# A change to a kernel

A Trainium2 kernel in Tile. Each change is traced through the code before it is run; then its result is given, and at the end why.

## The inputs

From the reference program:

~~~python
D_MODEL = 1024
BATCH = 1
SEQ = 1024
DEPTH = 1
DEC_BATCH = 8
DEC_SEQ = 1
PAST_LEN = 8192
PAGE_SIZE = 128
N_M_HEADS = 4
M_HEAD_DIM = D_MODEL // N_M_HEADS
M_WIDTH = N_M_HEADS * M_HEAD_DIM
CHUNK = 64
POOL_WINDOWS = (2, 4, 8, 16)
N_POOL_GROUPS = len(POOL_WINDOWS)
POOL_GROUP_DIM = D_MODEL // N_POOL_GROUPS
POOL_WIDTH = N_POOL_GROUPS * POOL_GROUP_DIM
POOL_BUF = max(POOL_WINDOWS) - 1
N_MEM = 256
N_X_HEADS = 4
X_HEAD_DIM = D_MODEL // N_X_HEADS
X_WIDTH = N_X_HEADS * X_HEAD_DIM
D_FF = ((8 * D_MODEL // 3 + 127) // 128) * 128
CONV_WIDTH = 3
N_BRANCH = 3
ALPHA = (2.0 * DEPTH) ** 0.25
BETA = (8.0 * DEPTH) ** -0.25
LN_EPS = 1e-5
NEG = -1e30
IN_SPLITS = (M_WIDTH, M_WIDTH, M_WIDTH, M_WIDTH, N_M_HEADS, N_M_HEADS, POOL_WIDTH, X_WIDTH, N_BRANCH * D_MODEL)
IN_WIDTH = sum(IN_SPLITS)
IN_OFFSETS = tuple(int(v) for v in np.cumsum(IN_SPLITS)[:-1])
F_GATE_OFF = 4 * M_WIDTH + N_M_HEADS
kernel_name = "hybrid_mlstm_pool_memxattn_step"
~~~

The reference program's inputs, by name, type and shape:

~~~text
x_prompt: float32 [1, 1024, 1024]
mem_prompt: float32 [1, 256, 1024]
x_sample: float32 [8, 1, 1024]
cache_mem_k: float32 [1, 8, 256, 4, 256]
cache_mem_v: float32 [1, 8, 256, 4, 256]
state_C: float32 [1, 8, 4, 256, 256]
state_n: float32 [1, 8, 4, 256]
state_m: float32 [1, 8, 4]
state_pool: float32 [1, 8, 15, 1024]
state_conv: float32 [1, 8, 2, 5632]
ln_in_g: float32 [1024]
ln_in_b: float32 [1024]
w_in: float32 [1, 1024, 9224]
b_in: float32 [1, 9224]
mh_g: float32 [1, 1024]
w_m_out: float32 [1, 1024, 1024]
w_pool: float32 [1, 4, 256, 256]
pool_scale: float32 [1, 1024]
w_mem_kv: float32 [1, 1024, 2048]
w_x_out: float32 [1, 1024, 1024]
w_o: float32 [1, 1024, 1024]
ln1_g: float32 [1, 1024]
ln1_b: float32 [1, 1024]
w_up: float32 [1, 1024, 5632]
conv_w: float32 [1, 3, 5632]
conv_b: float32 [1, 5632]
w_down: float32 [1, 2816, 1024]
ln2_g: float32 [1, 1024]
ln2_b: float32 [1, 1024]
~~~

## The kernel

This version passes the check below. Parts that the changes do not touch are left out, as marked.

~~~python
from contextlib import ExitStack
import concourse.bass as bass
import concourse.tile as tile
from concourse import mybir
from concourse.masks import make_identity
from concourse._compat import with_exitstack
F32 = mybir.dt.float32
F32R = mybir.dt.float32r
AF = mybir.ActivationFunctionType
OP = mybir.AluOpType
AX = mybir.AxisListType
D = 1024
# ... lines 13 to 70 left out
        while any(self.step(i) is not None for i in range(len(self.lanes))):
            pass
class Split:
    def __init__(self, src, nk, w):
        self.src, self.nk, self.w, self.raw, self.hi, self.pool, self.tile = src, nk, w, None, None, False, None
        self.early = False
class Unit:
    def __init__(self, split, col, nk, mov, evac, chunks=CHUNKS, m=128, ratio=1.0, before=None,
                 ahead=None, after=None, need=None):
        self.split, self.col, self.nk, self.mov, self.evac = split, col, nk, mov, evac
        self.chunks, self.m, self.ratio = chunks, m, ratio
        self.before, self.ahead, self.after, self.need = before, ahead, after, need
        self.wide = False
@with_exitstack
def tile_hybrid_step(ctx: ExitStack, tc: tile.TileContext, x_prompt, mem_prompt, x_sample, cache_mem_k,
# ... lines 86 to 98 left out
    pp = ctx.enter_context(tc.tile_pool(name="psum", bufs=1, space=bass.MemoryType.PSUM))
# ... lines 100 to 110 left out
    def raw_f(t):
        return t.bitcast(F32)
# ... lines 113 to 120 left out
    nc.scalar.activation(warm, ident[:, 0:1], AF.Copy)
# ... lines 122 to 134 left out
    def load(s):
        t = H("raw")[:, :1024] if s.early else wp.tile([128, 1024], F32, tag="w", name=nm("raw"))
        s.raw = t[:, :s.nk * s.w].rearrange("p (k c) -> p k c", k=s.nk)
        nc.sync.dma_start(s.raw, s.src)
    def split_part(s, k):
# ... lines 140 to 144 left out
        nc.scalar.activation(s.hi[:, ks], s.raw[:, ks], AF.Copy)
        (nc.gpsimd if s.pool else nc.vector).tensor_sub(s.lo[:, ks], s.raw[:, ks], raw_f(s.hi[:, ks]))
    def run_units(first_loads):
# ... lines 148 to 154 left out
        split = part = free = 0
        clock = last = space = 0.0
        def load_more(first=0):
            while len(here) < len(order):
                n = len(here)
                s = order[n]
                if n < first or n < min(split + 2, free + NW + 1) or s.early and n < split + EARLY:
                    load(s)
# ... lines 163 to 165 left out
        def tick(us, force=False):
            nonlocal split, part, clock, last
# ... lines 168 to 173 left out
            split_part(order[split], part)
            part += 1
            if part == PARTS:
                split, part = split + 1, 0
# ... lines 178 to 251 left out
    def load_rows():
        for dst, src, n in ((0, b_in[0, :4096], 32), (32, b_in[0, OFF_U:], 40), (72, mh_g[0], 8),
                            (80, pool_scale[0], 8), (88, ln_in_g, 8), (96, ln_in_b, 8), (104, ln1_g[0], 8),
                            (112, ln1_b[0], 8)):
            nc.sync.dma_start(rowsA[dst:dst + n], as_rows(src))
    def load_rest():
        for s in "BC":
            rows[s] = hp.tile([128, 128], F32, tag="h", name=f"rows{s}")
        for dst, t, src in ((0, rows["B"], conv_w[0, 0]), (44, rows["B"], conv_w[0, 1]), (0, rows["C"], conv_w[0, 2]),
                            (44, rows["C"], conv_b[0])):
            nc.sync.dma_start(t[dst:dst + 44], as_rows(src))
# ... lines 263 to 299 left out
    def normalise(out, src, mv, rs, n):
        nc.vector.tensor_scalar(out, src, mv[:n, 0:1], rs[:n], op0=OP.subtract, op1=OP.mult)
# ... lines 302 to 305 left out
    def to_features(rows, c0, n, g0, b0, wait, per=1, spill=None):
        for f in range(8):
# ... lines 308 to 315 left out
            if b0 == LIB:
                nc.scalar.activation(xhi[:, f, c0:c0 + n], tmp[:, :n], AF.Copy)
            else:
                nc.vector.tensor_copy(xhi[:, f, c0:c0 + n], tmp[:, :n])
            nc.vector.tensor_sub(xlo[:, f, c0:c0 + n], tmp[:, :n], raw_f(xhi[:, f, c0:c0 + n]))
# ... lines 321 to 355 left out
    def GX(s, bufs=4):
# ... lines 357 to 361 left out
    def mem_transposes():
        for k in range(8):
# ... lines 364 to 367 left out
            nc.scalar.activation(a, p[:, :256], AF.Copy)
            nc.vector.tensor_sub(b, p[:, :256], raw_f(a))
# ... lines 370 to 374 left out
    def kv_unit(j, split, col):
        f = j % 8
        def evac(ci, c0, n, p):
# ... lines 378 to 380 left out
            nc.scalar.activation(t, p[:, :256], AF.Copy)
        return Unit(split, col, 8, mov_mem, evac, chunks=((0, 256),))
# ... lines 383 to 402 left out
    for j, (s, c) in enumerate(weight_pairs(w_mem_kv[0], 0, 2048)):
# ... lines 404 to 406 left out
        if j == 0:
            def first():
# ... lines 409 to 412 left out
            u.before = first
        if j == 1:
            def second():
# ... lines 416 to 418 left out
            u.before = second
# ... lines 420 to 439 left out
    def gate_prepare():
        w = H("gatew", F32R)[:, :800].rearrange("p (k c) -> p k c", k=8)
        GateSplit.hi = w
        nc.vector.memset(raw_f(w), 0.0)
        for i, o in ((0, 0), (4, 32)):
            nc.vector.tensor_copy(w[:, :, o:o + 4], wg[:, :, i:i + 4])
            nc.vector.tensor_sub(w[:, :, 64 + o:68 + o], wg[:, :, i:i + 4], raw_f(w[:, :, o:o + 4]))
# ... lines 447 to 531 left out
    def head_unit(h, what, kt, split, col):
        f = {"q": 0, "k": 8, "v": 16, "o": 24}[what] + 2 * h + kt
        qi = "qkvo".index(what)
        def evac(ci, c0, n, p):
# ... lines 536 to 540 left out
            elif what == "k":
                nc.scalar.activation(t[:, c0:c0 + n], p[:, :n], AF.Identity, bias=kbias[:, f - 8:f - 7],
                                     scale=1.0 / 16.0)
            elif what == "v":
# ... lines 545 to 556 left out
    def halves(hi, lo, src, scale=None):
        if scale is None:
            nc.scalar.activation(hi, src, AF.Copy)
            nc.vector.tensor_sub(lo, src, raw_f(hi))
        else:
            nc.scalar.activation(hi, src, AF.Copy, scale=scale)
            nc.vector.scalar_tensor_tensor(lo, src, scale, raw_f(hi), op0=OP.mult, op1=OP.subtract)
    def product(out, w, x, first=True, last=True):
        (wh, wl), (xh, xl) = w, x
        nc.tensor.matmul(out, lhsT=wh, rhs=xh, start=first, stop=False)
        nc.tensor.matmul(out, lhsT=wh, rhs=xl, start=False, stop=False)
        nc.tensor.matmul(out, lhsT=wl, rhs=xh, start=False, stop=last)
    def g_mlstm(h):
        Q, K, V, O = ([heads[h, w, k] for k in range(2)] for w in "qkvo")
# ... lines 571 to 579 left out
        def A(c):
# ... lines 581 to 584 left out
            for k in range(2):
                nc.tensor.transpose(p1[:, 256 + k * 128:256 + (k + 1) * 128], V[k][:, sl], ident)
# ... lines 587 to 594 left out
            nc.gpsimd.memset(raw_f(v1[0][:, 256:258]), 1.0)
            nc.gpsimd.memset(raw_f(v1[1][:, 256:258]), 0.0)
# ... lines 597 to 606 left out
            if c:
                for k in range(2):
                    t = K1(dt=F32R)
                    nc.vector.tensor_copy(t[:, :128], Q[k][:, sl])
                    nc.vector.tensor_sub(t[:, 128:], Q[k][:, sl], raw_f(t[:, :128]))
# ... lines 612 to 614 left out
        def B(c):
# ... lines 616 to 632 left out
            if c:
                nc.scalar.activation(hc[:, :257], pn[:, :257], AF.Copy)
# ... lines 635 to 649 left out
        def Cc(c):
# ... lines 651 to 658 left out
            for i in range(2):
                nc.sync.dma_start(hnD[i][h, :, :, c * 128:(c + 1) * 128].rearrange("k p t -> p k t"), raw_f(t[i]))
# ... lines 661 to 680 left out
    def g_sample_mlstm():
        yield 4.0
        sr = H("srows")[0:32, :1024].rearrange("p (q d) -> p q d", q=4)
        for q2 in range(2):
# ... lines 685 to 689 left out
            nc.scalar.activation(sr[:, 2 * q2:2 * q2 + 2], p[0:32, :].rearrange("p (q d) -> p q d", q=2), AF.Copy)
# ... lines 691 to 744 left out
        for j in range(16):
# ... lines 746 to 757 left out
            for i in range(2):
                x = 8 * h + r + 4 * i
                for k in range(2):
                    t = K1()
                    nc.scalar.activation(t, vb[j // 2][:, 2 * i + r % 2], AF.Copy, scale=kwT[:, k, x:x + 1])
# ... lines 763 to 766 left out
            if r == 3:
                for i in range(2):
                    t = K1(4)
                    nc.scalar.activation(t, pq[64 * i + 32:64 * i + 36, :256], AF.Copy)
# ... lines 771 to 787 left out
        for h in range(4):
            for k in range(2):
                g = colA[:, MH + 2 * h + k:MH + 2 * h + k + 1]
                src = p[:, k * 32 + h * 8:k * 32 + (h + 1) * 8]
                a = sh[:, 0, k, h * 8:(h + 1) * 8]
                b = sh[:, 1, k, h * 8:(h + 1) * 8]
                halves(a, b, src, g)
        for i in range(2):
            for k in range(2):
                nc.sync.dma_start(hnD[i][:, k, :, T:].rearrange("h p b -> p h b"),
                                  raw_f(sh[:, i, k]).rearrange("p (h b) -> p h b", h=4))
# ... lines 799 to 812 left out
    def g_xattn(h):
# ... lines 814 to 820 left out
        def split_q(i):
            for k in range(2):
# ... lines 823 to 825 left out
                nc.vector.tensor_sub(t[:, 128:], q, raw_f(t[:, :128]))
# ... lines 827 to 880 left out
    def g_sample_xattn(h):
# ... lines 882 to 892 left out
        tiles = []
        def load(src, j):
            t = H("ck")[:, :1024].rearrange("p (b m d) -> p b m d", b=2, m=2)
            for i in range(2):
                nc.sync.dma_start(t[:, i], src[0, j + 4 * i, :, h].rearrange("(m p) d -> p m d", p=128))
            tiles.append(t)
        load(cache_mem_k, 0)
        load(cache_mem_k, 1)
        yield 10.0
        sc = sp.tile([128, 2, 8], F32, tag="sc", name=nm("sc"))
        for j in range(4):
            load(cache_mem_k, j + 2) if j < 2 else load(cache_mem_v, j - 2)
# ... lines 905 to 931 left out
        for j in range(4):
            if j < 2:
                load(cache_mem_v, j + 2)
# ... lines 935 to 942 left out
        for i in range(2):
            t = K1(4)
            nc.scalar.activation(t, po[64 * i + 32:64 * i + 36, :256], AF.Copy)
# ... lines 946 to 952 left out
        for k in range(2):
            a, b = OT[h][k]
            nc.vector.tensor_copy(a[:, T:], p[:, k * 8:k * 8 + 8])
            nc.vector.tensor_sub(b[:, T:], p[:, k * 8:k * 8 + 8], raw_f(a[:, T:]))
# ... lines 957 to 982 left out
    def xo1_unit(f, split, col):
        def evac(ci, c0, n, p):
            t = chunk_tile()
            nc.scalar.activation(t[:, :n], p[:, :n], AF.Copy)
# ... lines 987 to 1000 left out
        return Unit(split, col, 4, mov_o(2), evac, ahead=ahead, before=lambda: open_gate(2, f))
# ... lines 1002 to 1038 left out
    def load_hn(k):
        HN[k] = [H(f"hn{k}{p}", F32R) for p in "hl"]
        for i in range(2):
            nc.sync.dma_start(raw_f(HN[k][i]), hnD[i][k // 2, k % 2])
# ... lines 1043 to 1057 left out
        return Unit(split, col, 8, mov_hn, evac, ahead=ahead, before=lambda: open_gate(0, f))
# ... lines 1059 to 1092 left out
    def u_unit(f, split, col):
# ... lines 1094 to 1104 left out
        def pooled(u):
# ... lines 1106 to 1129 left out
            nc.scalar.activation(DT[f][0], d, AF.Copy)
            nc.vector.tensor_sub(DT[f][1], d, raw_f(DT[f][0]))
# ... lines 1132 to 1137 left out
    def po_unit(f, split, col):
# ... lines 1139 to 1152 left out
        def mixed(y, g, cs, last):
            (nc.vector if f == 7 else nc.gpsimd).tensor_add(y, y, g)
            yield
            nc.scalar.activation(MH_[f][:, cs], y, AF.Copy)
            nc.vector.tensor_sub(ML_[f][:, cs], y, raw_f(MH_[f][:, cs]))
# ... lines 1158 to 1200 left out
        return Unit(split, col, 8, mov_mix, evac, chunks=(chunk,), ahead=ahead)
# ... lines 1202 to 1227 left out
    def few_to_features(rows):
# ... lines 1229 to 1238 left out
        nc.vector.tensor_sub(xlo[:, :, T:], tmp, raw_f(xhi[:, :, T:]))
# ... lines 1240 to 1243 left out
        tiles = [t for t in tiles if t < 8]
        yield from to_features([(XN[t], 128) for t in tiles], tiles[0] * 128, len(tiles) * 128, L1G, L1B, 1.5,
                               spill=x1D)
        ready.append(f"ln1{tiles[-1]}")
    wo = {}
    for i, (chunk, tiles) in enumerate(PASSES):
# ... lines 1250 to 1256 left out
        on(units[-1], "after", lambda t=tiles, i=i, c0=chunk[0]: (side.add(0, f"rows1{i}", g_rows1(c0, t)),
                                                             side.add(1, f"ln1{i}", g_ln1(t))))
# ... lines 1259 to 1290 left out
    def g_conv(j, isb, rw):
# ... lines 1292 to 1298 left out
        nc.scalar.activation(tl[:, 2 * isb + j % 2, :], rw[:, T - 2:], AF.Copy)
# ... lines 1300 to 1316 left out
    def kept_rows(j):
# ... lines 1318 to 1322 left out
        nc.scalar.activation(o, q[0:10, :], AF.Copy)
# ... lines 1324 to 1327 left out
    def up_unit(j, isb, split, col):
        box = {}
        def evac(ci, c0, n, p):
# ... lines 1331 to 1333 left out
            nc.scalar.activation(box["r"][:, c0:c0 + n], p[:, :n], AF.Copy)
# ... lines 1335 to 1348 left out
    wq, made = [], {"load": 0, "key": 0, "obj": 0, "step": 0, "live": 0, "hold": 0}
    slots = []
    TX = {}
    class Weights:
        def __init__(self, src, steps=(0,)):
            self.src, self.w, self.f, self.steps = src, {}, {}, steps
            self.sums, self.small = 0, False
    def wf_tile(n=512):
        return place["wf"].tile([128, HT], F32, tag="wf", name=nm("wf"))[:, :n]
    def load_weights():
        while made["load"] < len(wq) and made["live"] + made["hold"] < NWF - 2:
            o = wq[made["load"]]
            key = tuple(o.src)[made["key"]]
            o.f[key] = wf_tile(o.src[key].shape[1] * 128)
            nc.sync.dma_start(o.f[key].rearrange("p (k c) -> p k c", c=128), o.src[key])
            made["live"] += 1
            made["key"] += 1
            if made["key"] == len(o.src):
                made["key"] = 0
                made["load"] += 1
    def sum_weights(o, n):
        f, add = o.f, nc.vector.tensor_add
        while o.sums < n:
            if made["obj"] == made["load"]:
                return False
            if o.sums == 0:
                f[5] = wf_tile()
                add(f[5], f[21], f[4])
            elif o.sums == 1:
                f[6] = wf_tile()
                add(f[6], f[5], f[1])
            else:
                add(f[21], f[1], f[21])
                f[7] = f.pop(21)
            o.sums += 1
        return True
    def prepare():
        if made["obj"] == len(wq) or not (slots or wq[made["obj"]].small):
            return False
        o = wq[made["obj"]]
        key = o.steps[made["step"]]
        if len(o.src) > 1:
            if not sum_weights(o, {1: 1, 2: 2}.get(key, 3)):
                return False
            if key == 3:
                nc.vector.tensor_add(o.f[2], o.f[2], o.f[6])
                o.f[3] = o.f[2]
        elif key not in o.f:
            return False
        src = o.f[key]
        n = src.shape[1]
        if o.small:
            slot = None
            t = place["wf"].tile([128, HT], F32R, tag="wf", name=nm("whs"))
            hi, lo = t[:, :n], t[:, n:2 * n]
            made["hold"] += 1
        else:
            slot = slots.pop(0)
            t = wp.tile([128, 1024], F32R, tag="w", name=nm("whl")) if slot == "w" else H("whl", F32R)
            hi, lo = t[:, :n], t[:, 512:512 + n]
        nc.scalar.activation(hi, src, AF.Copy)
        nc.vector.tensor_sub(lo, src, raw_f(hi))
        o.w[key] = [x.rearrange("p (k c) -> p k c", c=128) for x in (hi, lo)] + [slot]
        for k in {6: (1,), 7: (7,), 5: (5,), 3: (2, 3, 6), 4: (4,), 0: (0,)}.get(key, ()):
            o.f.pop(k)
        made["live"] -= key in (6, 7, 3, 4, 0)
        made["step"] += 1
        if made["step"] == len(o.steps):
            made["step"] = 0
            made["obj"] += 1
        load_weights()
        return True
    def ready_weights(o, key):
        while key not in o.w:
            if not prepare():
                assert False, (key, slots, made)
    def release(o, key):
        if o.small:
            made["hold"] -= 1
        else:
            slots.append(o.w[key][2])
    def x_part(m, k, s):
        if m in (6, 7, 4):
            a, b = part(m, 0, k), part(m, 1, k)
            return a[:, s * HB:(s + 1) * HB], b[:, s * HB:(s + 1) * HB]
        kk, c0 = {1: (0, 0), 2: (4, 0), 3: (4, HT), 5: (0, HT)}[m]
        c0 += s * HB
        return xhi[:, kk + k, c0:c0 + HB], xlo[:, kk + k, c0:c0 + HB]
    def open_ffn():
        wait_for("ln11")
        ph.close()
        for name in ("wf", "st"):
            place[name] = ph.enter_context(tc.tile_pool(name=f"ffn_{name}", reuse_waits="tile",
                                                        bufs=NWF if name == "wf" else 2))
        slots[:] = ["x", "x"]
        made["live"] = 6
        side.add(0, "parts", g_parts())
        side.add(1, "first", g_first())
    N1 = []
    def part(m, p, k):
        return TX[m][p][k // 2][:, k % 2 * HT:(k % 2 + 1) * HT]
    def g_parts():
        TX.update({m: [[H("tx", F32R)] for _ in range(2)] for m in (6, 7, 4)})
        V = nc.vector
        quarters = {}
        def load_half(k, a):
            h = H("xq") if k % 2 else None
            for b in range(2):
                x = h[:, b * HT:(b + 1) * HT] if k % 2 else wf_tile(HT)
                nc.sync.dma_start(x, x1D[k + 4 * a][:, b * HT:(b + 1) * HT])
                quarters.setdefault(k, []).append(x)
# ... lines 1460 to 1469 stand in the diff
        load_weights()
        yield 3.0
        for k in range(4):
            x11, x12, x21, x22 = quarters.pop(k)
            if k == 2:
                for m in (6, 7, 4):
                    for p in range(2):
                        TX[m][p].append(H("tx", F32R))
            n1 = wf_tile(HT) if k % 2 else x12
# ... lines 1479 to 1499 stand in the diff
        k = last_part.k
        h, l = xhi[:, k, HT:], xlo[:, k, HT:]
        nc.scalar.activation(h, N1[k], AF.Copy)
        nc.vector.tensor_sub(l, N1[k], raw_f(h))
        made["live"] -= 1
        last_part.k += 1
    last_part.k = 0
    def g_first():
        yield 12.0
        n = 0
        while not made.get("open"):
            o = wq[0]
            if prepare():
                yield 1.5
            elif made["load"] and o.sums < 3 and sum_weights(o, o.sums + 1):
                yield 1.5
            else:
                load_weights()
                yield 1.0
    on(units[n0 + 5], "before", open_ffn)
    on(units[-2], "before", lambda: slots.extend("ww"))
    on(units[-1], "before", lambda: slots.extend("www"))
    class Pair:
        def __init__(self, j):
            self.j = j
            a, b = j * 128, FF + j * 128
            q = lambda k, c: w_up[0, k * 512:(k + 1) * 512, c:c + 128].rearrange("(k p) c -> p k c", p=128)
            a11, a12, a21, a22 = q(0, a), q(1, a), q(0, b), q(1, b)
            self.w = Weights({1: a11, 21: a21, 4: a22, 2: a12}, SEQ)
            self.out = None
            wq.append(self.w)
    def small(s):
        return place["st"].tile([128, HB], F32, tag=s, bufs=2 if s == "u2" else 1, name=nm(s))
    class Half:
        def __init__(self, u, s):
            self.u, self.s = u, s
            self.c1, self.c2 = slice(s * HB, (s + 1) * HB), slice(HT + s * HB, HT + (s + 1) * HB)
            self.bank = {}
        def rows(self, i):
            if self.u.out is None:
                self.u.out = [R("hup"), R("hup")]
            return self.u.out[i]
        def product(self, m):
            u = self.u
            ready_weights(u.w, m)
            onto = {6: 1, 5: 1, 3: 1, 4: 7}.get(m)
            if onto is None:
                self.bank[m] = pp.tile([128, 512], F32, tag="d", bufs=3, name=nm("pd")) if m == 1 else PS("pd")
            p = self.bank[onto or m][:, :HB]
            wh, wl = u.w.w[m][:2]
            for k in range(4):
                xh, xl = x_part(m, k, self.s)
                for n, (a, b) in enumerate(((wh, xh), (wh, xl), (wl, xh))):
                    nc.tensor.matmul(p, lhsT=a[:, k], rhs=b, start=onto is None and k + n == 0,
                                     stop=k == 3 and n == 2, skip_group_check=onto is not None)
            if self.s:
                release(u.w, m)
            if m in (1, 6, 5):
                t = small({1: "t1", 6: "u2", 5: "v"}[m])
                nc.scalar.activation(t, p, AF.Copy)
                setattr(self, f"s{m}", t)
            elif m == 2:
                nc.vector.tensor_add(self.rows(0)[:, self.c1], p, self.s1)
            elif m == 3:
                nc.scalar.activation(self.rows(0)[:, self.c2], p, AF.Copy)
            elif m == 4:
                nc.vector.scalar_tensor_tensor(self.rows(1)[:, self.c1], p, -1.0, self.s6, op0=OP.mult, op1=OP.subtract)
        def c22(self):
            nc.vector.scalar_tensor_tensor(self.rows(1)[:, self.c2], self.bank[7][:, :HB], -1.0, self.s5, op0=OP.mult,
                                           op1=OP.subtract)
    def conv_pair(j, out):
        if j % 2 == 0:
            TL[j // 2] = sp.tile([128, 4, 10], F32, tag="tl", bufs=2, name=nm("tl"))
        tl = TL[j // 2]
        c = {}
        def begin(i):
            ft = j + NFF * i
            c[i] = R("cv")
            nc.scalar.activation(c[i], out[i], AF.Identity, bias=colB[:, 132 + ft:133 + ft],
                                 scale=colB[:, 88 + ft:89 + ft])
            nc.scalar.activation(tl[:, 2 * i + j % 2, :], out[i][:, T - 2:], AF.Copy)
# ... lines 1581 to 1605 left out
        before = None
# ... lines 1607 to 1645 left out
    def stage_split(gi, k, c0, c1):
        kk = (gi % 2) * 4 + k
        nc.scalar.activation(xhi[:, kk, c0:c1], stage[gi][k][:, c0:c1], AF.Copy)
        nc.vector.tensor_sub(xlo[:, kk, c0:c1], stage[gi][k][:, c0:c1], raw_f(xhi[:, kk, c0:c1]))
    piece = {}
    todo = [(k, b) for b in range(2) for k in range(4)]
    def early_stage(i, m):
# ... lines 1653 to 1658 left out
        def place_piece(k, b):
            c = slice(b * HT, (b + 1) * HT)
            nc.scalar.activation(xhi[:, k, c], piece[k, b], AF.Copy)
            nc.vector.tensor_sub(xlo[:, k, c], piece.pop((k, b)), raw_f(xhi[:, k, c]))
# ... lines 1663 to 1668 left out
        elif i == 2:
# ... lines 1670 to 1816 left out
    for i, (chunk, tiles) in enumerate(PASSES):
# ... lines 1818 to 1872 left out
~~~

## The check

Each version is built for the chip and then run in the instruction-level simulator with its race detector on. The run must end, and the outputs must be finite and agree with the reference within bounds. A version can fail by a data race, a semaphore race, a deadlock, NaN or inf, wrong values, a read of memory that it has not written, or a refusal by the build. The simulator fills memory that was never written with NaN and refuses most reads of bytes that still belong to an earlier tile. Tile gives a tile its slot at its first write; tiles of one tag take their slots in the order in which the code first writes them, while other ready work may be reordered; a deadlock over slots is found when the kernel is built.

## Change 1, to the kernel above

~~~diff
--- before.py
+++ after.py
@@ -1460,10 +1460,14 @@
         def load(k):
             load_half(k, 0)
             load_half(k, 1)
-        def split(m, k, src):
-            h, l = part(m, 0, k), part(m, 1, k)
-            nc.scalar.activation(h, src, AF.Copy)
-            V.tensor_sub(l, src, raw_f(h))
+        first, second = [], []
+        def split(*sums):
+            for m, k, src in second:
+                V.tensor_sub(part(m, 1, k), src, raw_f(part(m, 0, k)))
+            for m, k, src in first:
+                nc.scalar.activation(part(m, 0, k), src, AF.Copy)
+            second[:] = first
+            first[:] = sums
         load(0)
         load(1)
         yield 6.0
@@ -1479,21 +1483,23 @@
             V.tensor_sub(x22, x22, x12)
             V.tensor_sub(n1, x11, x12)
             N1.append(n1)
-            yield 1.0
-            split(7, k, x22)
+            split((7, k, x22))
+            if k == 1:
+                load_half(2, 0)
+            yield 1.5
             V.scalar_tensor_tensor(x11, x22, -1.0, x11, op0=OP.mult, op1=OP.subtract)
-            yield 1.2
-            split(6, k, x11)
-            if k == 0:
-                load_half(2, 0)
+            split((6, k, x11))
+            yield 1.5
+            if k == 1:
+                load_half(2, 1)
+            elif k == 2:
+                load(3)
             V.scalar_tensor_tensor(x21, x11, -1.0, x21, op0=OP.mult, op1=OP.subtract)
-            yield 1.2
-            split(4, k, x21)
-            if k == 0:
-                load_half(2, 1)
-            elif k == 1:
-                load(3)
-            yield 1.2
+            split((4, k, x21))
+            yield 1.5
+        split()
+        yield 0.8
+        split()
         made["live"] -= 2
         load_weights()
     def last_part():
~~~

### Trace

1. The diff, hunk by hunk.
- Hunk 1: `split(m, k, src)` becomes `split(*sums)` with two lists, `first` and `second`. It touches the `part(...)` views of the "tx" tiles and the sources held in "wf" and "xq" tiles.
- Hunk 2, top: `split((7, k, x22))`. `load_half(2, 0)` moves from k == 0 to k == 1, and the yields change.
- Hunk 2, middle: `load_half(2, 1)` moves from k == 0 to k == 1. `load(3)` moves from the end of k == 1 to the middle of k == 2.
- Hunk 2, end: two empty `split()` calls drain the lists before `made["live"] -= 2`.
No PSUM bank, hand semaphore or tile shape changes.

2. Does every sum get both instructions, high part before low? Each call emits subs for `second`, then copies for `first`, then runs `second[:] = first` and `first[:] = sums`.
- Call 1 (7,0): nothing emitted; first = [(7,0)].
- Call 2 (6,0): copy (7,0); second = [(7,0)].
- Call 3 (4,0): sub (7,0), copy (6,0).
- Call 4 (7,1): sub (6,0), copy (4,0).
- Call 5 (6,1): sub (4,0), copy (7,1).
- Call 6 (4,1): sub (7,1), copy (6,1).
- Call 7 (7,2): sub (6,1), copy (4,1).
- Call 8 (6,2): sub (4,1), copy (7,2).
- Call 9 (4,2): sub (7,2), copy (6,2).
- Call 10 (7,3): sub (6,2), copy (4,2).
- Call 11 (6,3): sub (4,2), copy (7,3).
- Call 12 (4,3): sub (7,3), copy (6,3), leaving second = [(6,3)] and first = [(4,3)].
- First `split()`: sub (6,3), copy (4,3). Second `split()`: sub (4,3).
All twelve sums receive a copy followed one call later by a sub. The slice assignments copy rather than alias, so `first[:] = sums` does not disturb `second`.

3. Is a source altered between its sum and its delayed reads? `x22` is written by `V.tensor_sub(x22, x22, x12)` and afterwards only read, by the `x11` operation and by copy and sub (7,k). `x11` is rewritten by the line just before `split((6, k, x11))`; later it is only read, by the `x21` operation and by copy and sub (6,k). `x21` is rewritten just before `split((4, k, x21))` and not again. `n1 = x12` for even k overwrites `x12`, which is never a split source. For k == 2 the names are rebound, but the lists hold the old views. The values agree with the old order.

4. Does a delayed `part` look up the right tile? `part` uses `TX[m][p][k // 2]`. The delayed sums (6,1) and (4,1), emitted at calls 7 and 8, carry k = 1, giving index 0. Index 1 is first needed at call 8 for copy (7,2), after the k == 2 block appended six tiles. The lookups are sound.

5. Are the quarters complete and in order when popped? `load_half(2, 0)` appends x1D[2], both halves; `load_half(2, 1)` appends x1D[6], both halves. Both run inside k == 1, so `quarters.pop(2)` yields x11, x12, x21, x22 as before. `load(3)` runs inside k == 2, before `quarters.pop(3)`. The DRAM source x1D is not touched by this generator, and `wait_for("ln11")` in `open_ffn` precedes it all. The old placement in k == 0 fed the same pops.

6. Does the later load exceed the six "wf" tiles reserved by `made["live"] = 6`? Live tiles are counted in code order.
- After `load(0)`: 4.
- In k == 1, `n1` is a new wf tile. Before it, call 3 has ended the use of x22(0); x11(0), x12(0) and x21(0) remain, so n1 makes 4.
- Call 4 emits sub (6,0), freeing x11(0). Left are x12(0), x21(0) and n1(1); `load_half(2, 0)` makes 5.
- Call 5 emits sub (4,0), freeing x21(0), so 4 remain. `load_half(2, 1)` makes 6.
- In k == 3, call 9 has freed x22(2). N1 of 0, 1 and 2 plus x11(2) and x21(2) make 5; `n1` makes 6.
The maximum is 6. `load_weights` keeps `made["live"] + made["hold"] < NWF - 2`, leaving two for `f[5]` and `f[6]`. No wf allocation waits on an instruction that stands after it in the code.

7. Is the count right when `made["live"] -= 2` runs? By then call 11 has emitted sub (4,2), the last read of a k == 2 split source. The four N1 tiles remain, matching 6 − 2 = 4, and `last_part` subtracts one each. The k == 3 quarters are views of H tiles and do not count here. Placing both drains before the subtraction is not even needed for wf, but it closes the last subs.

8. Can the "xq" and "tx" tiles run out of H slots? Formerly `load(3)` was issued when xq(1) was already finished, then six tx tiles followed: 6 + 2 + 6 = 14 from this generator. Now the order in k == 2 is call 7 with sub (6,1), call 8 with sub (4,1) and copy (7,2), then `load(3)`. Both k == 1 tiles have had their last read emitted: x22(1) at call 6, x11(1) at call 7, x21(1) at call 8. At `load(3)` there are 6 old tx, TX[7][0][1] and 2 xq, so 9; the remaining five tx bring 14. The peak is unchanged and is reached later. A slot is taken at first write, so the six early `H("tx")` calls take nothing. The total H count and other users, such as "whl", interleave in lines partly left out, so the sum cannot be formed; the growth from this generator is zero.

9. Could the order of first writes close a cycle across queues? At worst, the DMAs of `load(3)` on the sync queue wait for sub (4,1), which waits for copy (4,1), whose tile took its slot back at copy (4,0). Those instructions all precede the DMA in the code and depend on nothing behind it. `load_half(2, ...)` waits likewise on subs (7,0), (6,0) and (4,0) of the vector queue. The vector work of k == 2 does stall on quarters loaded shortly before, which costs time only.

10. Operands and synchronisation. Copies remain ScalarE activations from SBUF into F32R views; subs remain VectorE on SBUF tensors with `raw_f`. Copy and sub are on different engines, and the Trainium skill states that engines run in parallel and are ordered only by semaphores; here they touch tracked tiles, so the write of the high part and its read by the sub are ordered. VectorE neighbours are now a sub of an older sum next to a new combination; the skill warns that a same-engine read after write needs a semaphore, and x22 → x11 → x21 are tracked accesses as well.

11. Could a product read a low part before its delayed sub is emitted? `x_part` reads TX for m in 6, 7, 4, and the generator must be finished by then. The lines that open the pairs are left out. The loop's cost falls from 4.6 to 4.5 per k, plus 0.8 once, so its total is 18.8 against 18.4 in the loop. The end moves by 0.4, and the drain ends inside the same generator, so any draining of the lane covers it.

12. Weighing. Sources stay intact, each sum gets both halves, the wf peak is exactly 6 and the H peak stays 14. The riskiest new access is `load(3)` reusing xq slots while k == 1 sums are pending; sub (4,1) at call 8, just before it, closes that. The remaining doubt is the unseen point where consumers open. The forecast is a pass.

Verdict before the run: it passes the check (chance of passing: 89 in 100).

### Result

The version passed the check.

## Why change 1 passed

A near version deadlocked:

~~~text
DeadlockException: Deadlock detected!
Tile wf_2737_16432 (needed by I-16433, InstTensorTensor from kernel.py::1379) is waiting for a slot of tag 'wf' of pool 'ffn_wf' (bufs=12); all of that tag's slots are held by wf_2711_16277, wf_2712_16279, wf_2713_16281, wf_2723_16341, wf_2724_16343, wf_2725_16345, wf_2726_16347, wf_2731_16404, wf_2732_16406, wf_2733_16411, wf_2734_16413, wf_2735_16415.
Tile pd_2756_16584 (needed by I-16585, InstMatmult from kernel.py::208) is waiting for a slot of tag 'd' of pool 'psum' (bufs=3); all of that tag's slots are held by pd_2742_16457, pd_2747_16503, pd_2754_16546.
[cut]
~~~

From that version to this one:

~~~diff
--- before.py
+++ after.py
@@ -1485,16 +1485,16 @@
             N1.append(n1)
             split((7, k, x22))
+            if k == 1:
+                load_half(2, 0)
             yield 1.5
             V.scalar_tensor_tensor(x11, x22, -1.0, x11, op0=OP.mult, op1=OP.subtract)
             split((6, k, x11))
             yield 1.5
-            if k == 0:
-                load_half(2, 0)
+            if k == 1:
+                load_half(2, 1)
+            elif k == 2:
+                load(3)
             V.scalar_tensor_tensor(x21, x11, -1.0, x21, op0=OP.mult, op1=OP.subtract)
             split((4, k, x21))
-            if k == 0:
-                load_half(2, 1)
-            elif k == 1:
-                load(3)
             yield 1.5
         split()
~~~

The place most easily broken is the "wf" tag: delaying each sub by two `split` calls keeps a k = 0 quarter alive longer, while `made["live"] = 6` reserves only six slots for this generator. `load_weights` fills up to ten, and `f[5]` and `f[6]` take the last two of 12.

Here both half loads stand in k == 1. `load_half(2, 0)` follows `split((7, k, x22))`, whose call emits sub (6,0) and ends x11(0): 3 + 2 = 5. `load_half(2, 1)` follows the call that emits sub (4,0) and ends x21(0): 4 + 2 = 6.

The near version loaded both halves under `if k == 0`. After its third call only x22(0) was finished, so 3 + 4 = 7 tiles were held, with `n1` of k == 1 still to come. The message fits, by likely matching of its names: three early tiles, four weights, two and two k = 2 quarters and `f[5]` make 12. The waiting InstTensorTensor is at line 1379, by count `add(f[6], f[5], f[1])`. The next release, sub (6,0), comes later in the code on the same vector queue, which `tc.manual_schedule()` keeps in the written order, so the slot could not come. The rule comes from the code's reservation and the message. The older kernel also loaded in k == 0, but its `split` emitted both instructions at once, so x22(0) was finished before the first half load, and x11(0) and x21(0) as well before the second: 5 tiles after each, and 6 with `n1` of k == 1.

On a chip. No chip run of this version is shown, and a pass in the simulator leaves that open.

The trace in hindsight. The forecast was right. Step 6 decided it: it counted 4, 5 and 6 live "wf" tiles, placed each load after the sub that frees a slot, and kept two slots for `f[5]` and `f[6]`. The near run confirms that one tile more than six is fatal. Steps 2 and 7 recount correctly, as do the 14 tiles of step 8 and the 18.8 against 18.4 of step 11. Step 11 rested on left-out lines for the point where pairs open, and step 8 could not form the whole H total; the pass settles both.

To carry over. When a software pipeline delays the last read of pooled tiles, recount live tiles at every later load against the reserved number, and check that the releasing instruction precedes the load in the code, including slots that another generator takes from the same tag.
